# A change to a kernel

A Trainium2 kernel in raw Bass. Each change is traced through the code before it is run; then its result is given, and at the end why.

## The inputs

From the reference program:

~~~python
D_MODEL = 1024
BATCH = 1
SEQ = 256
DEPTH = 1
CTX_LEN = 256
GRID_W = 64
POOL_WINDOWS = (2, 4, 8, 16)
POOL_GROUPS = len(POOL_WINDOWS)
POOL_GROUP_DIM = 128
POOL_WIDTH = POOL_GROUPS * POOL_GROUP_DIM
GLA_HEADS = 4
GLA_DK = D_MODEL // 2
GLA_DV = D_MODEL
GLA_HK = GLA_DK // GLA_HEADS
GLA_HV = GLA_DV // GLA_HEADS
GLA_GATE_RANK = 16
GLA_GATE_NORMALIZER = 16.0
GLA_CHUNK = 64
N_BRANCHES = 2
IN_WIDTHS = (POOL_WIDTH, GLA_DK, GLA_DK, GLA_DV, GLA_DV, N_BRANCHES * D_MODEL, 2 * GLA_GATE_RANK)
IN_SPLITS = tuple(int(s) for s in np.cumsum(IN_WIDTHS)[:-1])
D_IN = int(sum(IN_WIDTHS))
N_GROUPS = 4
EXPERTS_PER_GROUP = 8
N_EXPERTS = N_GROUPS * EXPERTS_PER_GROUP
TOP_K_IN_GROUP = 2
D_EXPERT = D_MODEL // 2
MOD_CHUNKS = 6
EPS = 1e-6
DEPTH_2 = 2
HEAD_DIM = 64
N_MIXERS = 2
MOBA_HEADS = 16
MOBA_BLOCK = 256
MOBA_TOPK = 3
MOBA_Q_CHUNK = 32
DIL_GROUPS = ((128, 1), (512, 4), (2048, 16))
DIL_HEADS_PER_GROUP = 4
DIL_HEADS = DIL_HEADS_PER_GROUP * len(DIL_GROUPS)
def setup_inputs(seed=0):
    out = dict(first_inputs(seed))
    for name, value in second_inputs(seed + 1).items():
        if name != "x":
            out[name + "_2"] = value
    return out
def setup_inputs(seed=0):
    import zlib
    import numpy as np
    out = dict(_drawn_inputs(seed))
    spreads = {}
    factors = {'c_ctx': 3.33,
     'norm1_g': 3.456,
     'gla_a2_f': 3.613,
     'gla_a2_b': 3.747,
     'gla_onorm_g': 6.762,
     'pool_scale': 3.187,
     'router_grp_b': 64.0,
     'router_exp_b': 64.0,
     'norm2_g': 8.0}
    for name, (base, spread) in spreads.items():
        noise = np.random.default_rng([zlib.crc32(name.encode()), seed]).standard_normal(out[name].shape)
        drawn = base * np.exp(spread * noise) if base else spread * noise
        out[name] = jnp.asarray(drawn.astype(out[name].dtype))
    for name, factor in factors.items():
        out[name] = (out[name] * factor).astype(out[name].dtype)
    return out
~~~

## The kernel

This version passes the check below. Parts that the changes do not touch are left out, as marked.

~~~python
import numpy as np
import concourse.bass as bass
from concourse import mybir
from contextlib import ExitStack
P = 128
D = 1024
KT = D // P
T = 256
TT = T // P
CH = 64
NCH = T // CH
NH = 4
# ... lines 13 to 25 left out
ALPHA = 4.0 ** 0.25
# ... lines 27 to 31 left out
def constants():
# ... lines 33 to 35 left out
    parts = {
# ... lines 37 to 43 left out
    parts["cos"] = np.tile(np.cos(ang).astype(np.float32).T, (4, 1))
    parts["sin"] = np.tile(np.sin(ang).astype(np.float32).T, (4, 1))
# ... lines 46 to 74 left out
CONST_AT, _ = constants()
# ... lines 76 to 94 left out
MODS = (0, 2, 1, 3)
# ... lines 96 to 113 left out
def bank_plan():
# ... lines 115 to 144 left out
    for l in range(2):
        order += [("xT", (2 * l + 1, i), "V") for i in range(4)]
        order += [(f"ff{l}", (i, j), "V") for i in range(FF // 256) for j in range(2)]
# ... lines 148 to 161 left out
PARTS = {8: 2}
SLOT_OF, NTH, BEFORE, _held = [], [], [], {}
for _n, (_name, _s) in enumerate(SLABS):
    if _name == "moe":
        _slot = AHEAD_SLOTS[_s] if _s < AHEAD else SECOND_SLOTS.get(_s, TURN_SLOTS[_s % len(TURN_SLOTS)])
    elif _n < SLAB_AT["moe", 0]:
# ... lines 168 to 170 left out
    SLOT_OF.append(_slot)
    NTH.append(_held.get(_slot, (0, None))[0] + 1)
    BEFORE.append(_held.get(_slot, (0, None))[1])
# ... lines 174 to 187 left out
HALF_AT = {key: n for n, key in enumerate(HALVES)}
WB, FB = 2, 3
SUMMED = [h for h, (name, _, _) in enumerate(HALVES) if name == "w_o" or name[:-1] in ("proj", "ff_out")]
BUF_OF, PRIOR, _in = [], [], {}
for _h, (_name, _s, _u) in enumerate(HALVES):
    if _h < MIXER_HALVES:
        _buf = "m", {MIXER_HALVES - 2: WB, MIXER_HALVES - 1: 0}.get(_h, _h % WB)
    elif _name[:3] == "ff_":
        _buf = "w", (_h - HALF_AT[f"ff_in{_name[-1]}", 0, 0] + (2, 0)[int(_name[-1])]) % FB
    elif (_name, _s, _u) == ("proj1", 1, 0):
# ... lines 198 to 200 left out
    BUF_OF.append(_buf[1])
    PRIOR.append(_in.get(_buf))
    _in[_buf] = _h
BANK_AT = {(name, i): n for n, (name, i, _) in enumerate(_ORDER)}
OWNER = [o for _, _, o in _ORDER]
def build(nc, a, out):
# ... lines 207 to 213 left out
    with ctx:
        def sem(name):
            return ctx.enter_context(nc.semaphore(name))
        def sb(name, shape):
            return ctx.enter_context(nc.sbuf_tensor(name, shape, F32))
# ... lines 219 to 231 left out
        def at(o, *dims):
# ... lines 233 to 238 left out
            return v.rearrange(f"p ({names}) -> p {names}", **{f"x{i}": d for i, d in enumerate(dims)})
        def split_at(name, o, *dims):
            t = nc.alloc_sbuf_tensor_at(name, [P, int(np.prod(dims))], F32R, offset=arena_at + 4 * o)
            names = " ".join(f"x{i}" for i in range(len(dims)))
            return t[:, :].rearrange(f"p ({names}) -> p {names}", **{f"x{i}": d for i, d in enumerate(dims)})
# ... lines 244 to 305 left out
        xlo, xhi = xboth[:, 0, :, :], xboth[:, 1, :, :]
# ... lines 307 to 310 left out
        hres = at(20 * K1, TT, D)
        rsum_ = at(22 * K1, TT, D)
        ln_mix = at(38 * K1, 2, D)
        ln_mlp = at(40 * K1, 2, D)
# ... lines 315 to 358 left out
        lsum = sb("lsum", [P, TT, 2])
        nmean = sb("nmean", [P, TT])
# ... lines 361 to 374 left out
        over = sb("over", [P, TT, NE])
        n_over = sb("n_over", [P, 2])
        flag = ctx.enter_context(nc.sbuf_tensor("flag", [P, 1], mybir.dt.int32))
        nmax = sb("nmax", [P, TT, MOBA_H])
        ssum = sb("ssum", [P, TT, MOBA_H])
        share = sb("share", [P, TT, MOBA_H])
        least = sb("least", [P, TT, DIL_SLOTS])
# ... lines 382 to 387 stand in the diff
        acc = ctx.enter_context(nc.psum_tensor("acc", [P, TT, D], F32))
        consts_in = sem("consts_in")
        lr_in = sem("gate_rank_weights_in")
        pool_in = sem("pool_weights_in")
        router_in = sem("router_weights_in")
        ident_in = sem("identity_in")
        values_half_in = sem("first_half_of_third_value_slab_in")
# ... lines 395 to 415 left out
        ln_in = [sem("mix_norm_rows_in"), sem("mlp_norm_rows_in")]
        summed = sem("accumulated_half_done")
        acc_full = sem("token_tile_accumulated")
        column_done = sem("first_columns_of_second_tile_accumulated")
# ... lines 420 to 426 left out
        v_step = sem("vector_step")
        a_step = sem("scalar_step")
        names = "x1_ready part_ready part_high part_low bc_zero ones_ready tmp_ready base_ready ssq_ready lstd_ready centred_sum ht_ready hid_ready hlow_ready hsq_ready hhi_ready hlo_ready chi_ready clo_ready prehi_ready prelo_ready pre_used kT_done kc_done kT_ready ghi_ready glo_ready yhi_ready ylo_ready mlow_ready gated mixed zhi_ready zlo_ready abs_ready L_ready lr_ones whi_ready split_ready xhi_ready xlo_ready atthi_ready chosen_ready flag_ready pick_ready put_ready dcol_ready dsilu_scaled scol_zero scol_ready square_ready nstd_ready tn_ready mod_ready c_ready exp1_ready lr_part keys_ready cross_ready h_ready ez_ready ostd_ready on_ready z_ready lg_diff rexp_ready comb_ready ssq_half out_stored eps_ready ttok_ready gain_ready s1_ready hidT_ready put_done projected rope_read rot_ready value_ready scored masked max_ready exp_ready turned_done pT_ready weighted_done att_ready share_diff share_exp scaled_ready crossed_done attlo_ready".split()
        G = {n: sem(n) for n in names}
# ... lines 431 to 449 left out
        def finished(h):
# ... lines 451 to 461 left out
            return bank_full, BANK_AT[f"ff{l}", (i, 1)] + 1
        def half_of(h):
# ... lines 464 to 470 left out
            elif name == "pool_br":
# ... lines 472 to 477 left out
            elif BUF_OF[h] < WB:
# ... lines 479 to 497 left out
        def kT_bank(i):
            return acc[:, 0, 512 * i:512 * i + 512]
        def kc_bank(tt):
            return acc[:, 1, 512 * tt:512 * tt + 512]
# ... lines 502 to 522 left out
        def product_bank(i):
            return acc[:, 0, 512 * (i % 2):512 * (i % 2) + 512]
        def output_bank(l):
            return ring[:, 0, :] if l == 0 else acc[:, 1, 0:512]
        def cross_bank(l, g):
            return ring[:, 1 if l == 0 else 1 + g, :]
        def slab_freed(n):
# ... lines 530 to 536 left out
            if (name, s, 0) in HALF_AT:
                return G["split_ready"], max(h for h, (nm, s_, _) in enumerate(HALVES) if (nm, s_) == (name, s)) + 1
# ... lines 539 to 542 left out
            elif s in MODS:
# ... lines 544 to 573 left out
        def _(sp):
            def load(n, src):
                if BEFORE[n] is not None:
# ... lines 577 to 586 left out
            def load_expert(n, j, e):
# ... lines 588 to 594 left out
                elif SLOT_OF[n] in PARTS:
                    for i, part in enumerate(parted):
# ... lines 597 to 606 left out
            for (name, s), n in SLAB_AT.items():
# ... lines 608 to 614 left out
                if (name, s) == ("w_in", 1):
                    sp.wait_ge(G["bc_zero"], 4)
                    for j, dst in enumerate((bc_g1, bc_sh2, bc_gain2, bc_g2)):
# ... lines 618 to 671 left out
                elif name != "moe":
                    load(n, slab_source(name, s))
                    for l in range(2):
                        if n == SLAB_AT[f"qkv{l}", 0] + RING:
                            if l:
                                sp.wait_ge(G["ht_ready"], 4 * 4)
# ... lines 678 to 688 left out
                elif 3 <= s < looped or s >= looped + per * (TURNS - 3) and s != 3 * NE - 2:
# ... lines 690 to 703 left out
                    elif SLOT_OF[n] == 9:
                        sp.wait_ge(G["ht_ready"], 4)
# ... lines 706 to 735 left out
            for i in range(4):
                tt, q = divmod(i, 2)
                sp.wait_ge(G["ht_ready"], 4 * 5 + i + 1)
                f = slice(512 * q, 512 * q + 512)
                sp.dma_start(out[0][tt * P:(tt + 1) * P, f], hres[:, tt, f]).then_inc(G["out_stored"], 16)
# ... lines 741 to 751 left out
        def _(act):
            n_step = [0]
            def link(ins):
                n_step[0] += 1
                ins.then_inc(a_step, 1)
                act.wait_ge(a_step, n_step[0])
# ... lines 758 to 812 left out
            for n, (src, name) in enumerate(((ctok, "ctx"), (xtok, "x"))):
                act.wait_ge(tokens_in[name], 16)
                for tt in range(TT):
                    i = TT * n + tt
                    act.activation(squares[i], src[:, tt, :], ACT.Square, accum_out=nss[:, i:i + 1]).then_inc(G["square_ready"], 1)
# ... lines 818 to 870 left out
            for half in range(2):
                act.activation(ez[half], ez[half], ACT.Exp, scale=-1.0).then_inc(G["exp1_ready"], 1)
            pre_hi(3)
            for half in range(2):
                act.wait_ge(G["exp1_ready"], half + 1)
                act.activation(ez[half], ez[half], ACT.Ln, bias=1.0).then_inc(G["ez_ready"], 1)
# ... lines 877 to 985 left out
            def token_std(n, tt, src, dst, eps, bias=0.0):
                act.activation(dst, src, ACT.Square, bias=bias, accum_out=lss[:, tt:tt + 1]).then_inc(G["ssq_ready"], 1)
# ... lines 988 to 992 left out
            def residual_square(tt, q, n):
# ... lines 994 to 997 left out
                act.activation(at(44 * K1 + 512 * tt, 512), xres[:, tt, f], ACT.Square, accum_out=lsum[:, tt, q:q + 1]).then_inc(G["ssq_half"], 1)
            def residual_std(tt):
                act.wait_ge(G["ssq_half"], tt + 3)
                act.activation(lss[:, tt:tt + 1], lsum[:, tt, 0:1], ACT.Identity, bias=lsum[:, tt, 1:2]).then_inc(G["ssq_ready"], 1)
# ... lines 1002 to 1019 left out
            for tt in range(TT):
                act.wait_ge(G["ht_ready"], 2 * tt + 2)
# ... lines 1022 to 1058 left out
            def x_high(n, i):
                tt, q = divmod(i, 2)
                b = take("xT", (n, i)).rearrange("p (k t) -> p k t", k=4)
                act.activation(xhi[:, 4 * q:4 * q + 4, tt * P:(tt + 1) * P], b, ACT.Copy).then_inc(G["xhi_ready"], 1)
            def layer_std(n, tt):
                act.wait_ge(G["centred_sum"], TT * (n - 1) + tt + 1)
# ... lines 1065 to 1073 left out
            for l in range(2):
# ... lines 1075 to 1085 left out
                def exps(g, j):
# ... lines 1087 to 1089 left out
                    act.activation(sc[:, j, P:SC_W], sc[:, j, P:SC_W], ACT.Exp, bias=nmax[:, 1, h:h + 1],
                                   accum_out=ssum[:, 1, h:h + 1]).then_inc(G["exp_ready"], 1)
# ... lines 1092 to 1194 left out
        def _(dve):
            n_step = [0]
            def link(ins):
                n_step[0] += 1
                ins.then_inc(v_step, 1)
                dve.wait_ge(v_step, n_step[0])
# ... lines 1201 to 1203 left out
            def step(ins):
                ins.then_inc(v_step, 1)
                n_step[0] += 1
# ... lines 1207 to 1275 left out
            for q in range(2):
# ... lines 1277 to 1285 left out
                for kt in range(4 * q, 4 * q + 4):
                    dve.tensor_scalar(x_mod[:, kt, :], xT[:, kt, :], scale1[:, 0, kt:kt + 1], mod[:, kt, 0:1], ALU.mult, ALU.add).then_inc(G["h_ready"], 1)
# ... lines 1288 to 1316 left out
            for half in range(2):
                dve.wait_ge(G["ez_ready"], half + 1)
                for st in (2 * half, 2 * half + 1):
                    v = L[:, 2 * st:2 * st + 2, :]
                    dve.tensor_tensor(v, v, ez[half][:, 2 * (st % 2):2 * (st % 2) + 2, :], ALU.subtract).then_inc(G["L_ready"], 1)
# ... lines 1322 to 1363 left out
            dve.wait_ge(v_step, n_step[0])
# ... lines 1365 to 1391 left out
            for h in range(NH):
# ... lines 1393 to 1401 left out
                dve.wait_ge(v_step, n_step[0])
                for k in range(2):
                    dve.tensor_tensor(cross[:, h % 2, k, P * k:P * k + P], diagonal[:, 0, k, :], diagonal[:, 1, k, :], ALU.add).then_inc(G["cross_ready"], 1)
# ... lines 1405 to 1420 left out
            link(dve.reciprocal(orstd[:, :, :], orstd[:, :, :]))
# ... lines 1422 to 1426 left out
            def parts_added(name, i):
                c = pair_step(name, i)
                for j in range(2):
# ... lines 1430 to 1432 left out
                    dve.tensor_tensor(s, b[:, T:2 * T], s, ALU.add).then_inc(freed["V"], 1)
# ... lines 1434 to 1458 left out
            for i in range(8):
# ... lines 1460 to 1469 left out
                if i == 3:
                    dve.wait_ge(bc2_in, 16)
                    moved(dve, "mod_bc", 9)
                    link(dve.scalar_tensor_tensor(bc_gain2, bc_gain2, 1.0, bc_n2, ALU.add, ALU.mult))
                if i == 4:
                    on_diagonal = at(31 * K1, KT, P)
                    moved(dve, "mod_bc", 7)
                    link(dve.tensor_tensor(on_diagonal, bc_sh2.rearrange("p (k f) -> p k f", k=KT), ident.unsqueeze(1).to_broadcast([P, KT, P]), ALU.mult))
                    link(dve.tensor_reduce(shift2, on_diagonal, AX.X, ALU.add))
                if i == 5:
                    weighted_shift = at(31 * K1, KT, NG + NE)
                    dve.wait_ge(router_in, 16 * 4)
                    link(dve.tensor_tensor(weighted_shift, w_rt, shift2.unsqueeze(2).to_broadcast([P, KT, NG + NE]), ALU.mult))
                    link(dve.tensor_reduce(base, weighted_shift.rearrange("p k e -> p e k"), AX.X, ALU.add))
                    b_ = base[0:NG + NE, :]
                    dve.scalar_tensor_tensor(b_, ident[0:NG + NE, 0:NG + NE], rb[:, 0:1], b_, ALU.mult, ALU.add).then_inc(G["base_ready"], 1)
# ... lines 1486 to 1496 left out
            for i in range(4):
# ... lines 1498 to 1503 left out
                dve.tensor_tensor(z, z, v, ALU.add).then_inc(G["z_ready"], 1)
# ... lines 1505 to 1508 left out
            def rstd(n, tt):
                dve.wait_ge(G["lstd_ready"], TT * n + tt + 1)
                link(dve.reciprocal(lrstd[:, tt:tt + 1], lstd[:, tt:tt + 1]))
            def summed_tile(n, tt):
                if tt == 0:
                    dve.wait_ge(acc_full, n + 1)
                else:
                    last = ("w_o", 1, 1) if n == 0 else HALVES[HALF_AT[f"ff_in{n // 2}", 0, 0] - 1] if n % 2 else (f"ff_out{n // 2 - 1}", FF // 512 - 1, 1)
                    dve.wait_ge(*finished(HALF_AT[last]))
            half = [slice(512 * q, 512 * q + 512) for q in range(2)]
            moved(dve, "mod_bc", 11)
            dve.wait_ge(x_again, 16)
            def residual_of_mixer(tt, q):
                f = half[q]
                link(dve.tensor_tensor(tmp[:, tt, f], acc[:, tt, f], bc_g1[:, f], ALU.mult))
                dve.tensor_tensor(xres[:, tt, f], tmp[:, tt, f], xres[:, tt, f], ALU.add).then_inc(G["x1_ready"], 1)
            def gained(tt, q, n):
                dve.wait_ge(G["x1_ready"], n)
                dve.tensor_tensor(tmp[:, tt, half[q]], xres[:, tt, half[q]], bc_gain2[:, half[q]], ALU.mult).then_inc(G["tmp_ready"], 1)
            def normed(tt):
                rstd(0, tt)
                dve.wait_ge(G["tmp_ready"], tt + 3)
                for f in half:
                    dve.scalar_tensor_tensor(h2tok[:, tt, f], tmp[:, tt, f], lrstd[:, tt:tt + 1], bc_sh2[:, f], ALU.mult, ALU.add).then_inc(G["ht_ready"], 1)
# ... lines 1533 to 1537 left out
            summed_tile(0, 0)
            residual_of_mixer(0, 1)
            gained(0, 1, 3)
            summed_tile(0, 1)
# ... lines 1542 to 1547 left out
            for tt in range(TT):
                dve.scalar_tensor_tensor(b[:, tt, :], take("router", tt)[:, 0:NG + NE], lrstd[:, tt:tt + 1], base, ALU.mult, ALU.add).then_inc(freed["V"], 1)
# ... lines 1550 to 1558 left out
            step(dve.tensor_reduce(m1, lge, AX.X, ALU.max))
            link(dve.tensor_reduce(gm, lgg, AX.X, ALU.max))
            step(dve.tensor_tensor(eq, lge, of_groups(m1), ALU.is_equal))
            dve.tensor_tensor(gdiff, lgg, of_tiles(gm), ALU.subtract).then_inc(G["lg_diff"], 1)
            link(dve.tensor_tensor(geq, lgg, of_tiles(gm), ALU.is_equal))
            step(dve.tensor_tensor(key, eq, first8, ALU.mult))
            link(dve.tensor_tensor(gkey, geq, first4, ALU.mult))
            step(dve.tensor_reduce(km, key, AX.X, ALU.max))
            link(dve.tensor_reduce(gkm, gkey, AX.X, ALU.max))
            step(dve.tensor_tensor(one, first8, of_groups(km), ALU.is_equal))
            link(dve.tensor_tensor(grp, first4, of_tiles(gkm), ALU.is_equal))
            link(dve.scalar_tensor_tensor(next_, one, -3.0e38, lge, ALU.mult, ALU.add))
            link(dve.tensor_reduce(m2, next_, AX.X, ALU.max))
            link(dve.tensor_tensor(eq, next_, of_groups(m2), ALU.is_equal))
            link(dve.tensor_tensor(key, eq, first8, ALU.mult))
            link(dve.tensor_reduce(km, key, AX.X, ALU.max))
            link(dve.tensor_tensor(two, first8, of_groups(km), ALU.is_equal))
            link(dve.tensor_tensor(eq, one, two, ALU.add))
# ... lines 1577 to 1596 left out
            link(dve.tensor_reduce(gsum, gexp, AX.X, ALU.add))
            link(dve.scalar_tensor_tensor(w1_, drop, 1.0, of_tiles(gsum), ALU.add, ALU.mult))
            link(dve.reciprocal(w1_, w1_))
            link(dve.tensor_tensor(w2_, w1_, drop, ALU.mult))
            step(dve.tensor_tensor(one, one, of_groups(w1_), ALU.mult))
            link(dve.tensor_tensor(two, two, of_groups(w2_), ALU.mult))
            link(dve.tensor_tensor(one, one, two, ALU.add))
            dve.tensor_tensor(comb[:, :, 0:NE].rearrange(by_group, g=NG), one, of_groups(grp), ALU.mult).then_inc(G["comb_ready"], 1)
            dve.wait_ge(G["comb_ready"], 1)
            step(dve.scalar_tensor_tensor(over[:, :, :], pos[:, :, 0:NE], float(CAP), comb[:, :, 0:NE], ALU.is_gt, ALU.mult))
# ... lines 1607 to 1634 left out
            with dve.If(overflow > 0):
                dve.sem_inc(d_used, 1)
                with dve.Fori(0, NE) as e:
# ... lines 1638 to 1640 left out
                    for i, part in enumerate(parted):
# ... lines 1642 to 1655 left out
            def x_low(n, i):
# ... lines 1657 to 1659 left out
                v = xhi[:, 4 * q:4 * q + 4, tt * P:(tt + 1) * P].bitcast(F32)
                dve.tensor_tensor(xlo[:, 4 * q:4 * q + 4, tt * P:(tt + 1) * P], b, v, ALU.subtract).then_inc(freed["V"], 1)
            dve.wait_ge(fin_in, 16)
            for tt in range(TT):
                rstd(1, tt)
                for f in half:
                    dve.scalar_tensor_tensor(hres[:, tt, f], acc[:, tt, f], lrstd[:, tt:tt + 1], fin_g[:, f], ALU.mult, ALU.mult).then_inc(G["ht_ready"], 1)
            split_lo(MIXER_HALVES)
            for i in range(4):
                x_low(0, i)
            split_lo(MIXER_HALVES + 1)
# ... lines 1671 to 1689 stand in the diff
                        step(dve.scalar_tensor_tensor(hres[:, tt, f], rsum_[:, tt, f], nmean[:, tt:tt + 1], rows_[:, 0, f], ALU.add, ALU.mult))
                def shifted(tt):
                    rstd(n + 1, tt)
                    for f in parts[tt]:
                        dve.scalar_tensor_tensor(hres[:, tt, f], hres[:, tt, f], lrstd[:, tt:tt + 1], rows_[:, 1, f], ALU.mult,
                                                 ALU.add).then_inc(G["ht_ready"], 2 // len(parts[tt]))
                first_residual()
                dve.wait_ge(*landing)
                scaled(0)
                shifted(0)
                second_residual()
                scaled(1)
                shifted(1)
                if n < 4:
                    for i in range(4):
                        x_low(n, i)
            for l in range(2):
                h0 = HALF_AT[f"qkv{l}", 0, 0]
                ct, st = (C(n).unsqueeze(1).to_broadcast([P, 2, T]) for n in ("cos", "sin"))
                def rotary(i):
# ... lines 1710 to 1722 left out
                    dve.tensor_tensor(dst[:, 1, :], by_cos[:, 1, :], by_sin[:, 0, :], ALU.add).then_inc(G["rot_ready"], 1)
                def masked(g, j):
# ... lines 1725 to 1728 left out
                    dve.tensor_tensor(sc[:, j, :], ring[:, j, 0:SC_W], masks[:, g if l else 0, :], ALU.add).then_inc(G["masked"], 1)
# ... lines 1730 to 1747 left out
                def normalised(g):
                    f = share[:, :, GROUP * g:GROUP * g + GROUP]
                    dve.wait_ge(G["exp_ready"], heads_before(l, g) + GROUP)
                    link(dve.reciprocal(f, ssum[:, :, GROUP * g:GROUP * g + GROUP]))
# ... lines 1752 to 1759 left out
                if l == 0:
                    for i, (kind, g) in enumerate(PRODUCTS[0]):
# ... lines 1762 to 1778 left out
                else:
# ... lines 1780 to 1804 left out
                    link(dve.tensor_reduce(least[:, :, :], n12.rearrange(by_slot, g=3), AX.X, ALU.min))
# ... lines 1806 to 1808 left out
                    link(dve.tensor_tensor(s12, s12, f12, ALU.mult))
                    link(dve.tensor_reduce(total[:, :, :], s12.rearrange(by_slot, g=3), AX.X, ALU.add))
                    link(dve.reciprocal(total[:, :, :], total[:, :, :]))
                    link(dve.tensor_tensor(grouped(f12), grouped(f12), over_groups(total[:, :, :]), ALU.mult))
# ... lines 1813 to 1823 left out
                layer_norm(2 * l + 1, ln_mix, (ln_in[0], 32 * (l + 1)))
                for i in range(FB):
                    split_lo(hf + i)
                for i in range(NFF):
                    c = NFF * l + i
                    s, v = hsum[:, i % 2, :, :], hsq[:, i % 2, :, :]
                    for j in range(2):
                        b = take(f"ff{l}", (i, j))
                        dve.wait_ge(G["hlow_ready"], 2 * c + j + 1)
                        dve.tensor_tensor(s[:, j, :], b[:, T:2 * T], s[:, j, :], ALU.add).then_inc(freed["V"], 1)
                    moved(dve, f"ff{l}", (i, 1))
                    if c >= 2:
                        dve.wait_ge(G["hid_ready"], 2 * c - 2)
                    dve.scalar_tensor_tensor(v, s, 0.0, s, ALU.max, ALU.mult).then_inc(G["hsq_ready"], 1)
                    dve.wait_ge(G["hid_ready"], 2 * c + 1)
                    dve.tensor_tensor(hidlo[:, i % HB, :, :], v, hidhi[:, i % HB, :, :].bitcast(F32), ALU.subtract).then_inc(G["hid_ready"], 1)
                    for j in (2 * i + 2, 2 * i + 3):
                        if FB <= j < 2 * NFF:
                            split_lo(hf + j)
                if l == 0:
                    split_lo(HALF_AT["qkv1", 0, 0])
                layer_norm(2 * l + 2, ln_mlp, (ln_in[1], 32 * (l + 1)))
                if l == 0:
                    split_lo(HALF_AT["qkv1", 0, 0] + 1)
        @block.tensor
        def _(pe):
            def bank(name, i):
                g = BANK_AT[name, i]
                if g >= RB:
                    pe.wait_ge(*freed_by(g - RB))
                return bank_of(name, i)
            def arrive(name, s, k, w):
                n = SLAB_AT[name, s]
# ... lines 1857 to 1862 left out
            def turn(name, i, src, tt, q):
                b = bank(name, i)
# ... lines 1865 to 1888 left out
            def paired(name, i, h, both, m0=0):
                wh, wl = weights(h)
                ks = wh.shape[1]
                for j in range(2):
                    b = bank(name, (i, j))
                    m = slice((m0 + j) * P, (m0 + j + 1) * P)
                    for kt in range(ks):
                        pe.matmul(b.rearrange("p (s t) -> p s t", s=2), wh[:, kt, m], both[:, :, kt, :], start=(kt == 0), stop=False,
# ... lines 1897 to 1899 left out
            def pair_half(banks, h):
                wh, wl = weights(h)
                for j, b in enumerate(banks):
                    m = slice(j * P, (j + 1) * P)
                    for kt in range(KT):
                        pe.matmul(b.rearrange("p (s t) -> p s t", s=2), wh[:, kt, m], xboth[:, :, kt, :], start=(kt == 0), stop=False,
                                  skip_group_check=True)
                        ins = pe.matmul(b[:, T:2 * T], wl[:, kt, m], xhi[:, kt, :], start=False, stop=(kt == KT - 1), skip_group_check=True)
                    full(ins)
            def first_half(bank_part, h, n, done):
                _, wh, wl = half_of(h)
                pe.wait_ge(G["whi_ready"], h + 1)
                passes = ((wh, xhi), (wl, xhi), (wh, xlo)) if n == 0 else ((wh, xhi), (wh, xlo), (wl, xhi))
# ... lines 1913 to 1926 stand in the diff
                                            stop=last, skip_group_check=True)
                            if last:
                                done(j, ins)
            pe.wait_ge(ident_in, 16)
            pe.wait_ge(rows_in, 16 * len(VEC_ROWS))
            b = bank("vectors", 0)
            full(pe.transpose(b[:, 0:NVEC], rows[0:NVEC, :], ident[0:NVEC, 0:NVEC]))
            for n, (name, src) in enumerate((("c_tiles", ctok), ("x_tiles", xtok))):
# ... lines 1935 to 1937 left out
            def mod_rows(s):
                if s == 0:
                    pe.wait_ge(G["scol_ready"], 1)
                parts = {MODS[1]: scale_half_in, MODS[-1]: mod_half_in}
                b = bank("mod_rows", s)
                if s in parts:
                    pe.wait_ge(parts[s], 16)
# ... lines 1945 to 1947 left out
                for half in range(2):
                    if s == MODS[1] and half:
                        kept_busy(acc[:, 1, 512:], 2, P)
                        mod_cols(MODS[0])
                    if s in parts and half:
                        arrive("mod", s, KT, 512)
                    for g in range(4):
                        kt = 4 * half + g
                        ins = pe.matmul(b[32 * g:32 * g + 32, :], scol[:, kt, :], w[:, kt, :], start=(half == 0), stop=(half == 1))
                full(ins)
            def mod_cols(s):
                moved(pe, "mod_rows", s)
                b = bank("mod_cols", s)
# ... lines 1961 to 1963 left out
            def mod_bc(s):
                b = bank("mod_bc", s)
                if s == 4:
                    pe.wait_ge(G["ones_ready"], 1)
                pe.wait_ge(G["part_high"], s - 3)
                pe.matmul(b, ones_r[:, :], mod_high, start=True, stop=False)
                pe.wait_ge(G["part_low"], s - 3)
                full(pe.matmul(b, ones_r[:, :], mod_low[s % 2], start=False, stop=True))
            def t_columns(h, hi, lo, tt):
# ... lines 1973 to 1985 stand in the diff
                wh, wl = weights(h)
                ks, w = wh.shape[1], wh.shape[2]
                for tt in tiles:
                    t_ = slice(tt * P, (tt + 1) * P)
                    for k in range(ks):
                        if ready and tt == 0:
                            ready(k0 + k)
                        for j in range(w // 512):
                            o, c = acc[:, tt, f0 + 512 * j:f0 + 512 * j + 512], slice(512 * j, 512 * j + 512)
                            pe.matmul(o, hi[:, k0 + k, t_], wh[:, k, c], start=(first and k == 0), stop=False, skip_group_check=True)
                            pe.matmul(o, hi[:, k0 + k, t_], wl[:, k, c], start=False, stop=False, skip_group_check=True)
                            ins = pe.matmul(o, lo[:, k0 + k, t_], wh[:, k, c], start=False, stop=(last and k == ks - 1), skip_group_check=True)
# ... lines 1998 to 2005 left out
            def turned_tokens(n, src, name="xT"):
                for i in range(4):
                    tt, q = divmod(i, 2)
                    b = bank(name, (n - 1, i) if name == "xT" else i)
                    if i in KEPT[n]:
                        kept_busy(b, 2 if n == 1 else 3)
                    pe.wait_ge(G["ht_ready"], 4 * n + i + 1)
# ... lines 2013 to 2015 left out
            def keys_x(u, passes, i):
                _, wh, wl = pre_half(u)
                for p_ in passes:
                    w, x = ((wh, hhi), (wl, hhi), (wh, hlo))[p_]
# ... lines 2020 to 2028 left out
            def t_pre(o, i, hi, lo, tt, blocks=range(KT // 2)):
                u = PRE[i][2]
                _, wh, wl = pre_half(i)
                t_ = slice(tt * P, (tt + 1) * P)
                for k in blocks:
                    kt = KT // 2 * u + k
                    pe.matmul(o, hi[:, kt, t_], wh[:, k, :], start=(kt == 0), stop=False, skip_group_check=True)
                    pe.matmul(o, hi[:, kt, t_], wl[:, k, :], start=False, stop=False, skip_group_check=True)
                    ins = pe.matmul(o, lo[:, kt, t_], wh[:, k, :], start=False, stop=(kt == KT - 1), skip_group_check=True)
# ... lines 2038 to 2040 left out
            kept_busy(acc[:, 1, 512:], 2, P)
            mod_cols(MODS[1])
            kept_busy(acc[:, 1, 512:], 6, P)
# ... lines 2044 to 2056 left out
            b = bank("lr", 0)
# ... lines 2058 to 2065 left out
            def gates_of(tt):
                moved(pe, "lr", 0)
                for j in range(4):
                    p_ = slice(32 * j, 32 * j + RANK + 1)
                    full(pe.matmul(bank("z", (tt, j)), lrT[p_, tt * P:(tt + 1) * P], a2[p_, :], start=True, stop=True))
# ... lines 2071 to 2080 left out
            def pre_tokens(i0, banks, hi, lo, last=True):
                for u in range(2):
                    pe.wait_ge(G["prelo_ready"], i0 + u + 1)
                    for tt, b in enumerate(banks):
# ... lines 2085 to 2089 left out
            pre_tokens(2, [bank("v", i) for i in (0, 1)], hhi, hlo, last=False)
            pe.wait_ge(consts_in, 16)
            for i in range(4):
                d, hp = divmod(i, 2)
                pe.wait_ge(G["L_ready"], d + 1)
                b = bank("cum", i)
# ... lines 2096 to 2102 left out
            for i in range(4):
                d, tt = divmod(i, 2)
                b = bank("remc", i)
# ... lines 2106 to 2111 left out
            pre_tokens(2, [bank("v", i) for i in (2, 3)], chi, clo)
            mod_bc(5)
            banks = [bank("qT", i) for i in range(2)]
            for u in range(2):
                pe.wait_ge(G["prelo_ready"], 4 + u + 1)
                _, wh, wl = pre_half(4 + u)
                for i, b in enumerate(banks):
                    for k in range(KT // 2):
                        kt = KT // 2 * u + k
                        for j in range(2):
                            m = slice((2 * i + j) * P, (2 * i + j + 1) * P)
                            ins = three(b[:, j * T:(j + 1) * T], wh[:, k, m], wl[:, k, m], hhi[:, kt, :], hlo[:, kt, :],
# ... lines 2124 to 2128 left out
            pre_tokens(6, [bank("v", i) for i in (4, 5)], hhi, hlo, last=False)
            mod_bc(6)
            pre_tokens(6, [bank("v", i) for i in (6, 7)], chi, clo)
            mod_bc(7)
            moved(pe, "v", 7)
            def states(h):
                hk, hv = slice(h * P, (h + 1) * P), slice(h * HV, (h + 1) * HV)
                b = bank("s0", h)
# ... lines 2137 to 2140 left out
            def crossings(h):
                for d in range(2):
                    b = bank("sT", (h, d))
# ... lines 2144 to 2153 left out
            def read_out(h):
# ... lines 2155 to 2157 left out
                b = bank("o", h)
# ... lines 2159 to 2176 left out
            pre_tokens(8, [bank("u", i) for i in range(2)], hhi, hlo)
# ... lines 2178 to 2180 left out
            for i in range(2):
                b = bank("pool", i)
# ... lines 2183 to 2191 left out
            for i in range(2):
                b = bank("y1", i)
# ... lines 2194 to 2204 left out
            b = bank("base", 0)
# ... lines 2206 to 2221 left out
            def opened(tt):
                for f in range(0, D, 512):
                    ins = pe.matmul(acc[:, tt, f:f + 512], ident, xres[:, tt, f:f + 512], start=True, stop=False, skip_group_check=True)
# ... lines 2225 to 2259 left out
            def experts(it, first, last=False, static=True):
# ... lines 2261 to 2283 left out
                def down_slab(j):
# ... lines 2285 to 2290 left out
                    parts = parted if at_slot in PARTS else [slot[at_slot]]
# ... lines 2292 to 2303 left out
                for j in range(EXPERTS_PER_TURN):
# ... lines 2305 to 2359 left out
                    for i in range(2):
                        if not first or j or i:
                            pe.wait_ge(G["put_done"], it * 8 * EXPERTS_PER_TURN + (8 * j + 4 * i))
                        for g in range(4):
                            tt, p_ = (g + i) % 2, slice(32 * g, 32 * g + 32)
                            pe.matmul(acc[:, tt, D // 4 * g:D // 4 * (g + 1)], putT[p_, j, tt * P:(tt + 1) * P], ys[p_, :],
# ... lines 2366 to 2371 left out
            with pe.If(pe.value_load(flag[0:1, 0:1]) > 0):
# ... lines 2373 to 2379 left out
                with pe.Fori(0, NE) as e:
# ... lines 2381 to 2393 left out
                    for kt in range(4):
                        for tt in range(TT):
                            for f in range(0, D, 512):
                                ins = pe.matmul(acc[:, tt, f:f + 512], dhid[:, kt, tt * P:(tt + 1) * P], w2[kt][:, f:f + 512], start=False,
# ... lines 2398 to 2403 left out
            turned_tokens(1, hres)
            for l in range(2):
                h0 = HALF_AT[f"qkv{l}", 0, 0]
                def project(i, kt):
# ... lines 2408 to 2419 left out
                    wh, wl = weights(h0 + i) if kt == 0 else half_of(h0 + i)[1:]
                    b = product_bank(i)
                    for j in range(2):
                        o, first, last = b[:, j * T:(j + 1) * T], kt == 0 and j == 0, kt == KT - 1
                        if kind == "v":
                            t_ = slice(j * P, (j + 1) * P)
                            pe.matmul(o, xhi[:, kt, t_], wh[:, kt, :], start=first, stop=False, skip_group_check=True)
                            pe.matmul(o, xhi[:, kt, t_], wl[:, kt, :], start=False, stop=False, skip_group_check=True)
                            ins = pe.matmul(o, xlo[:, kt, t_], wh[:, kt, :], start=False, stop=last, skip_group_check=True)
                        else:
                            m = slice(j * P, (j + 1) * P)
                            ins = three(o, wh[:, kt, m], wl[:, kt, m], xhi[:, kt, :], xlo[:, kt, :], first, last)
                    if kt == KT - 1:
                        ins.then_inc(G["projected"], 1)
                def scores(g):
# ... lines 2435 to 2440 left out
                    for tt, keys in ((0, P), (1, T)):
                        o = slice(P * tt, P * tt + keys)
                        for half in range(2):
                            for j in range(GROUP):
                                p_ = slice(32 * j, 32 * j + 32)
                                ins = pe.matmul(ring[:, j, o], rot[p_, 0, half, tt * P:(tt + 1) * P], rot[p_, 1, half, 0:keys],
                                                start=(half == 0), stop=(half == 1))
                                if tt and half:
# ... lines 2449 to 2476 left out
                def proj_step(g, tt, k):
                    if tt == 0 and k == 0:
                        pe.wait_ge(G["attlo_ready"], groups_before(l, g) + 1)
                    wh, wl = weights(h1_ + g) if tt == 0 and k == 0 else half_of(h1_ + g)[1:]
                    t_ = slice(tt * P, (tt + 1) * P)
                    hi, lo = atthi[:, 2 * g + k, t_], attlo[:, 2 * g + k, t_]
                    for q in range(2):
                        o, c = acc[:, tt, 512 * q:512 * q + 512], slice(512 * q, 512 * q + 512)
                        pe.matmul(o, hi, wh[:, k, c], start=(g == 0 and k == 0), stop=False, skip_group_check=True)
                        pe.matmul(o, hi, wl[:, k, c], start=False, stop=False, skip_group_check=True)
                        ins = pe.matmul(o, lo, wh[:, k, c], start=False, stop=(g == GROUPS[l] - 1 and k == 1), skip_group_check=True)
# ... lines 2488 to 2491 left out
                def proj_passes(g, tt):
                    _, wh, wl = half_of(h1_ + g)
# ... lines 2494 to 2496 left out
                    for n, (rows_, w) in enumerate(((atthi, wh), (atthi, wl), (attlo, wh))):
# ... lines 2498 to 2501 left out
                        for k in range(2):
                            for q in range(2):
                                c = slice(512 * q, 512 * q + 512)
                                ins = pe.matmul(acc[:, tt, c], rows_[:, 2 * g + k, t_], w[:, k, c], start=False, stop=(n == 2 and k == 1),
# ... lines 2506 to 2510 left out
                if l == 0:
                    for i, (kind, g) in enumerate(PRODUCTS[0]):
# ... lines 2513 to 2540 left out
                else:
                    for i, (kind, g) in enumerate(PRODUCTS[1]):
# ... lines 2543 to 2567 left out
                    for k in range(2):
                        proj_step(0, 0, k)
                    crossed(2)
                    for g, tt in ((0, 1), (1, 0), (2, 0), (1, 1)):
                        for k in range(2):
                            proj_step(g, tt, k)
                    proj_last(2)
# ... lines 2575 to 2589 stand in the diff
                hidden_in(0)
                for i in range(1, NFF):
                    hidden_in(i)
                    if i < NFF - 1:
                        hidden_out(i - 1).then_inc(summed, 1)
                hidden_out(NFF - 2, (0,))
                hidden_out(NFF - 1, (0,))
# ... lines 2597 to 2599 left out
                if l == 0:
                    turned_tokens(3, hres)
# ... lines 2602 to 2618 left out
~~~

## The check

Each version is built for the chip and then run in the instruction-level simulator with its race detector on. The run must end, and the outputs must be finite and agree with the reference within bounds. A version can fail by a data race, a semaphore race, a deadlock, NaN or inf, wrong values, a read of memory that it has not written, or a refusal by the build. The simulator fills memory that was never written with NaN and refuses most reads of bytes that still belong to an earlier tile. The race detector takes semaphore waits and drains, with what follows from them, as order. Queue order serves between TensorE's matmuls and transposes, except in the row-tile case below; on another engine it does not order a compute instruction's write after an earlier compute instruction's read, whatever the distance. It also counts as data races, when nothing orders them, two engines on one PSUM bank and 32-partition quadrant, reads included; two matmuls from different row tiles of one tiling mode into one bank and quadrant; and two Pool instructions in which different Q7 cores both read or both write the same 16 partitions, the cores being counted from each operand's start partition. A wait on an engine's compute instruction covers its earlier compute instructions. Most reads of SBUF or PSUM bytes last written under another tensor's name are refused, padding included.

## Change 1, to the kernel above

~~~diff
--- before.py
+++ after.py
@@ -382,6 +382,7 @@
         total = sb("total", [P, TT, DIL_SLOTS])
         RB = 4
         OPENED = 2
+        LAST_COLUMNS = slice(0, 512), slice(512, 768), slice(768, 1024)
         ROUTER_BLOCKS = 3
         KEPT = {1: (0,), 2: (2,), 3: (2,), 4: (2,)}
         ring = ctx.enter_context(nc.psum_tensor("ring", [P, RB, 512], F32))
@@ -1671,19 +1672,25 @@
             def layer_norm(n, rows_, landing):
                 def first_residual():
                     summed_tile(n, 0)
-                    step(dve.scalar_tensor_tensor(rsum_[:, 0, :], hres[:, 0, :], ALPHA, acc[:, 0, :], ALU.mult, ALU.add, accum_out=lsum[:, 0, 0:1]))
+                    for q, f in enumerate(half):
+                        step(dve.scalar_tensor_tensor(rsum_[:, 0, f], hres[:, 0, f], ALPHA, acc[:, 0, f], ALU.mult, ALU.add, accum_out=lsum[:, 0, q:q + 1]))
                     dve.wait_ge(v_step, n_step[0])
-                    dve.tensor_scalar(nmean[:, 0:1], lsum[:, 0, 0:1], -1.0 / D, None, ALU.mult).then_inc(G["centred_sum"], 1)
+                    dve.tensor_scalar(nmean[:, 0:1], lsum[:, 0, 0:1], lsum[:, 0, 1:2], -1.0 / D, ALU.add, ALU.mult).then_inc(G["centred_sum"], 1)
                 def second_residual():
-                    for q, f in enumerate(half):
-                        if q == 0:
-                            dve.wait_ge(column_done, n)
+                    for i, f in enumerate(LAST_COLUMNS):
+                        if i < 2:
+                            dve.wait_ge(column_done, 2 * (n - 1) + i + 1)
                         else:
+                            link(dve.tensor_tensor(lsum[:, 0, 0:1], lsum[:, 1, 0:1], lsum[:, 1, 1:2], ALU.add))
                             summed_tile(n, 1)
-                        step(dve.scalar_tensor_tensor(rsum_[:, 1, f], hres[:, 1, f], ALPHA, acc[:, 1, f], ALU.mult, ALU.add, accum_out=lsum[:, 1, q:q + 1]))
+                        ins = dve.scalar_tensor_tensor(rsum_[:, 1, f], hres[:, 1, f], ALPHA, acc[:, 1, f], ALU.mult, ALU.add, accum_out=lsum[:, 1, min(i, 1):min(i, 1) + 1])
+                        if i == 1:
+                            link(ins)
+                        else:
+                            step(ins)
                     dve.wait_ge(v_step, n_step[0])
-                    dve.tensor_scalar(nmean[:, 1:2], lsum[:, 1, 0:1], lsum[:, 1, 1:2], -1.0 / D, ALU.add, ALU.mult).then_inc(G["centred_sum"], 1)
-                parts = [(slice(0, D),), half]
+                    dve.tensor_scalar(nmean[:, 1:2], lsum[:, 0, 0:1], lsum[:, 1, 1:2], -1.0 / D, ALU.add, ALU.mult).then_inc(G["centred_sum"], 1)
+                parts = half, half
                 def scaled(tt):
                     dve.wait_ge(G["centred_sum"], TT * (n - 1) + tt + 1)
                     for f in parts[tt]:
@@ -1913,14 +1920,12 @@
                 for w, x in passes:
                     if w is wl:
                         pe.wait_ge(G["split_ready"], h + 1)
-                    by_columns = n % 2 and w is wh and x is xhi
-                    steps = [(kt, (j,)) for j in range(2) for kt in range(KT)] if by_columns else [(kt, (0, 1)) for kt in range(KT)]
-                    for kt, columns in steps:
+                    for kt in range(KT):
                         if kt % 4 == 0 and x is xlo:
                             moved(pe, "xT", (n, 2 + kt // 4))
                         elif kt % 4 == 0 and w is wh and x is xhi:
                             pe.wait_ge(G["xhi_ready"], 4 * n + 2 + kt // 4 + 1)
-                        for j in columns:
+                        for j in range(2):
                             o, opens = bank_part(j, x is xlo)
                             last = (w, x) == passes[-1] and kt == KT - 1
                             ins = pe.matmul(o, w[:, kt, j * P:(j + 1) * P], x[:, kt, :], start=(w is wh and x is xhi and kt == 0 and opens),
@@ -1973,13 +1978,13 @@
                 wh, wl = weights(h)
                 ks = wh.shape[1]
                 t_ = slice(tt * P, (tt + 1) * P)
-                for f in range(0, D, 512):
-                    o, c = acc[:, tt, f:f + 512], slice(f, f + 512)
+                for i, c in enumerate(LAST_COLUMNS):
+                    o = acc[:, tt, c]
                     for k in range(ks):
                         pe.matmul(o, hi[:, k, t_], wh[:, k, c], start=False, stop=False, skip_group_check=True)
                         pe.matmul(o, hi[:, k, t_], wl[:, k, c], start=False, stop=False, skip_group_check=True)
                         ins = pe.matmul(o, lo[:, k, t_], wh[:, k, c], start=False, stop=(k == ks - 1), skip_group_check=True)
-                    if f == 0:
+                    if i < 2:
                         ins.then_inc(column_done, 1)
                 return ins
             def t_half(h, hi, lo, k0, first, last, f0, tiles=(0, 1), ready=None):
@@ -2575,15 +2580,13 @@
                 turned_tokens(2 * l + 2, hres)
                 def hidden_in(i):
                     h = HALF_AT[f"ff_in{l}", i // 2, i % 2]
+                    banks = [bank(f"ff{l}", (i, j)) for j in range(2)]
                     if i == 0:
-                        banks = []
                         def bank_part(j, low):
-                            if j == len(banks):
-                                banks.append(bank(f"ff{l}", (0, j)))
                             return banks[j][:, 0:T] if low else banks[j][:, T:2 * T], True
                         first_half(bank_part, h, 2 * l + 1, lambda j, ins: full(ins))
                     else:
-                        pair_half([bank(f"ff{l}", (i, j)) for j in range(2)], h)
+                        pair_half(banks, h)
                 def hidden_out(i, tiles=(0, 1)):
                     pe.wait_ge(G["hid_ready"], 2 * (NFF * l + i) + 2)
                     return t_half(HALF_AT[f"ff_out{l}", i // 2, i % 2], hidhi[:, i % HB], hidlo[:, i % HB], 0, i == 0, i == NFF - 1, 0, tiles)
~~~

### Trace

1. Hunks in diff order.
 - `LAST_COLUMNS` adds three column ranges: 0:512, 512:768, 768:1024.
 - `first_residual` splits tile 0 into two halves, with sums in `lsum[:, 0, 0:1]` and `lsum[:, 0, 1:2]`. `nmean[:, 0:1]` now adds both.
 - `second_residual` goes from two steps to three, waits on `column_done` at new values, and adds a `tensor_tensor` into `lsum[:, 0, 0:1]`. `parts` becomes `half, half`.
 - `first_half` loses `by_columns`; the order is `kt` outer, `j` inner.
 - `t_columns` writes tile `tt` of `acc` in three ranges and increments `column_done` twice.
 - `hidden_in` takes both ring banks before `first_half`.

2. `first_residual`. For q=0 and q=1 it reads `acc[:, 0, f]` after `summed_tile(n, 0)`, which waits `acc_full` at n+1. The two instructions write different columns of `rsum_` and different cells of `lsum`. `dve.wait_ge(v_step, n_step[0])` follows, so both accumulator outputs have landed before `nmean` reads them. The operands of `dve.tensor_scalar(nmean[:, 0:1], lsum[:, 0, 0:1], lsum[:, 0, 1:2], -1.0 / D, ALU.add, ALU.mult)` have the form the old code used for tile 1: a [P, 1] pointer and an immediate. Both cells are written under the name `lsum` before this read. This place is sound.

3. `column_done` counts. Each `t_columns` call now increments at i=0 and i=1, so two per call. The waits are `2 * (n - 1) + i + 1`: for n=1, 1 and 2; for n=2, 3 and 4; for n=4, 7 and 8. The old code had one increment per call and a wait at n, so there is one call per norm, and the new values agree with two per call. No deadlock and no ambiguous count arises here.

4. Which PSUM bytes do the three ranges cover? `acc` is `[P, TT, D]` F32, so one tile holds 1024 fp32 = 4096 bytes = two banks of 2 KiB. `ring` is [P, 4, 512], which is four whole banks, and `acc` is the other four, so the two fill all eight and `acc` starts on a bank boundary. For tt=1, columns 0:512 are one bank, and columns 512:1024 are the next. Therefore 512:768 (bytes 0 to 1023 of that bank) and 768:1024 (bytes 1024 to 2047) lie in the same bank, on all four quadrants.

5. Does the Vector read of 512:768 overlap TensorE writes to 768:1024? TensorE at i=1 runs the matmuls over `c` = 512:768, and the last carries `ins.then_inc(column_done, 1)`. It then goes straight to i=2 and issues `pe.matmul(o, hi[:, k, t_], wh[:, k, c], ...)` with `o = acc[:, tt, 768:1024]`. Inside the loop there is no wait of any kind between i=1 and i=2; `weights(h)` was called before the loop.
 Vector at i=1 with n=1 waits `column_done` at 2, which is met as soon as the 512:768 range is done. It then issues the `scalar_tensor_tensor` reading `acc[:, 1, 512:768]`. The wait for the third range, `summed_tile(n, 1)`, stands in the `else` branch for i=2, after that read. So the read is ordered after the second range only, and the writes of the third range are ordered neither before nor after it.

6. Is that a conflict when the columns are disjoint? The Trainium skill's page on PSUM says a TensorE write and a VectorE read in one bank and quadrant at the same time raise a collision even on disjoint columns, and that guarding must go by bank and quadrant, not by address. The check counts two engines on one bank and quadrant, reads included, as a data race. The old split at 512 kept the reader in the first bank while TensorE filled the second; the new split at 768 does not. For i=0 the read of 0:512 is still in a different bank from the later writes, so that step remains clean. The pair at i=1 is unordered in each of the four norms, whatever the timing.

7. Remaining part of `second_residual`. At i=1 `link(ins)` waits for the residual, and its own count covers the i=0 step. The added `tensor_tensor` then reads `lsum[:, 1, 0:1]` and `lsum[:, 1, 1:2]`, both landed. It overwrites `lsum[:, 0, 0:1]`, whose earlier reader, the tile-0 `nmean`, incremented `centred_sum`. `scaled(0)` waited on that at TT*(n-1)+1, so the overwrite is ordered. At i=2 `min(i, 1)` = 1 reuses `lsum[:, 1, 1:2]`, after the link has closed its reader. The final mean adds the sum of 0:768 and the sum of 768:1024, so the value is right.

8. `parts = half, half`. `shifted` increments `ht_ready` by `2 // len(parts[tt])` = 1 per half, so tile 0 still adds 2 and each norm adds 4. `turned_tokens` waits `4 * n + i + 1`; for tile 0, q=0 it needs one increment and reads only the first 512 columns, which that increment covers. The accounting holds. Between `scaled` and `shifted` the `rstd` link waits on all `v_step` counts, so the unlinked `step` writes of `hres` have landed.

9. `first_half` with `kt` outer. On the first pass, kt=0 waits `xhi_ready` at 4n+3 and kt=4 at 4n+4. In the calls from `hidden_in`, each `j` column opens its own ring bank with start at kt=0, and the two groups lie in different banks, so alternating them clears nobody's bits. `done(j, ins)` fires at kt = KT-1 for j=0 and then j=1, so the `full` order is unchanged.

10. `hidden_in` with early banks. The plan places four `xT` entries immediately before `ff{l}` (0,0) and (0,1). With RB=4 these two wait on the freeing of `xT` entries 0 and 1. Vector frees them in `x_low(n, 0)` and `x_low(n, 1)`, and those need only turned tokens and `xhi`, both issued before `hidden_in(0)`. No cycle appears. For i≥1 the two banks are taken in the same order as before.

11. Weighing. No operand is refused by the printed rules, no wait count is unreachable, and the arithmetic is consistent. The fault is step 5: Vector reads `acc[:, 1, 512:768]` while TensorE may write `acc[:, 1, 768:1024]` in the same bank and quadrants with nothing ordering them. It exists on every schedule as a missing order, first at n=1. The forecast is a data race from this PSUM bank conflict.

Verdict before the run: it fails with a data race (chance of passing: 4 in 100).

### Result

The version failed with a data race.

~~~text
PsumBankConflict: PSUM bank conflict (core 0): DVE READ(acc) and the earlier PE WRITE(acc) both use PSUM bank 7, partitions 0-31, and nothing orders them: the earlier instruction is PE instruction #4427 and engine DVE is only synchronized with PE instructions through #4421.
Prior Instruction I-8728 :  PE Matmult out=[dt.float32@acc_set+1792:[[2048, 128], [1, 256]]] in=[dt.float32r@whi_53_set+1792:[[4096, 128], [1, 256]], dt.float32r@attlo_58_set+1920:[[2048, 128], [1, 128]]] start_tensor_calc=False stop_tensor_calc=True tile_size=(128, 128) tile_position=(0, 0)  update:S[accumulated_half_done]++1
Current Instruction I-3303 : DVE TensorScalarPtr wait:S[first_columns_of_second_tile_accumulated]>=2 out=[dt.float32@arena_set+24064:[[45056, 128], [1, 256]], dt.float32@lsum_set+3:[[4, 128], [1, 1]]] in=[dt.float32@arena_set+22016:[[45056, 128], [1, 256]], 1.4142135623730951, dt.float32@acc_set+1536:[[2048, 128], [1, 256]]] op0=AluOpType.mult reverse0=False op1=AluOpType.add reverse1=False apply_transpose=False is_tensor_scalar_addr=False is_scalar_tensor_tensor=True is_tensor_tensor_scan=False negate_second_output=False  update:S[vector_step]++1
~~~

## Trying a fix

Step 5 found this: Vector's read at `acc` offset 1536 (columns 512:768 of tile 1), released by `column_done` at 2, is unordered against TensorE's write at offset 1792 (768:1024). Both use PSUM bank 7. The read must wait for the last write there.

~~~diff
--- before.py
+++ after.py
@@ -1679,9 +1679,10 @@
                 def second_residual():
                     for i, f in enumerate(LAST_COLUMNS):
-                        if i < 2:
-                            dve.wait_ge(column_done, 2 * (n - 1) + i + 1)
+                        if i == 0:
+                            dve.wait_ge(column_done, 2 * (n - 1) + 1)
+                        elif i == 1:
+                            summed_tile(n, 1)
                         else:
                             link(dve.tensor_tensor(lsum[:, 0, 0:1], lsum[:, 1, 0:1], lsum[:, 1, 1:2], ALU.add))
-                            summed_tile(n, 1)
                         ins = dve.scalar_tensor_tensor(rsum_[:, 1, f], hres[:, 1, f], ALPHA, acc[:, 1, f], ALU.mult, ALU.add, accum_out=lsum[:, 1, min(i, 1):min(i, 1) + 1])
                         if i == 1:
~~~

`summed_tile(n, 1)` waits for the increment on the last matmul of 768:1024, so both later reads follow every write to that bank. Columns 0:512 keep their early read in another bank. The odd `column_done` counts stay right, since each call still increments twice, in TensorE order. The new wait needs nothing from Vector that was not needed before, so a deadlock is unlikely. A fault in left-out lines that the first one hid is the main risk. Chance of passing: 90 in 100.

The patched version passed the check.

The run confirms that waiting for the last increment before reading 512:768 removes the conflict, and that no hidden fault fails this check; the patched version was not run on a chip. The patch cures the fault. It gives up the overlap of that read with the matmuls of 768:1024. The split at 768 and the second `column_done` increment remain. The second increment no longer releases a read of its own, but the waits at 3, 5 and 7 still count it, so it could not be dropped without changing them. The other hunks passed together, none alone.

## Why change 1 failed

The deciding rule stands on the Trainium skill's page on PSUM: two engines on one bank and quadrant collide even at disjoint columns. Before the change, `t_columns` handed over at column 512, a bank boundary, and the read of the second half stood behind `summed_tile(n, 1)`. By that page a chip would be harmed if the accesses overlap: error 1004 and mostly wrong data for the reader. This kernel on a chip: not run.

The trace in hindsight. Steps 4 to 6 decided it and hold for the pair that the message names. That message also bears out the bank alignment that step 4 took from the declared shapes.

Step 3's one `t_columns` call per norm, and so step 6's claim for all four norms, rest on call sites that are left out; the failing run shows the first only. The patched version still waits `column_done` at 1, 3, 5 and 7, and its run ended, so at least seven increments came.

Step 10 leans on lines of `x_low` and on the call sites of `x_high`, which are left out. The patched version keeps the `first_half` and `hidden_in` edits, the halves of `first_residual`, the added `tensor_tensor` and `parts = half, half`, so its run bears out steps 2 and 7 to 10 as far as this check reaches.

To carry over. When a change splits a PSUM accumulation into finer column ranges so that another engine can read early, check that each handover falls on a 2 KiB bank boundary, or that the read and the later matmuls into the bank and quadrants it reads are ordered, as when the reader also waits for the last of them; a semaphore for finished columns does not protect the reader from later matmuls into the same bank and quadrant.
